# A change to a kernel

A Trainium2 kernel in Tile. Each change is traced through the code before it is run; then its result is given, and at the end why.

## The inputs

From the reference program:

~~~python
D_MODEL = 1024
BATCH = 1
SEQ = 1024
DEPTH = 1
DEC_BATCH = 1
DEC_SEQ = 1024
PAST_LEN = 128
N_META = 16
GRID_W = 64
HEAD_DIM = 64
N_Q_HEADS = 8
N_KV_HEADS = 2
ATTN_WIDTH = N_Q_HEADS * HEAD_DIM
KV_WIDTH = N_KV_HEADS * HEAD_DIM
LRU_WIDTH = D_MODEL - ATTN_WIDTH
LRU_BLOCKS = 8
LRU_BLOCK_W = LRU_WIDTH // LRU_BLOCKS
IN_WIDTH = ATTN_WIDTH + 2 * KV_WIDTH + 2 * LRU_WIDTH
CONV_W = 4
CONV_LEFT = 2
LRU_C = 8.0
ROPE_AXIS_DIM = HEAD_DIM // 2
ROPE_THETA = 10000.0
Q_BLOCK = 128
FFN_HIDDEN = -(-8 * D_MODEL // (3 * 256)) * 256
EPS = 1e-6
kernel_name = "hymba_griffin_axial_gqa_encoder"
_drawn_inputs = setup_inputs
def setup_inputs(seed: int = 0) -> dict:
    key = jax.random.key(seed)
    ks = jax.random.split(key, 24)
    f32 = jnp.float32
    nrm = lambda k, shape, scale: scale * jax.random.normal(k, shape, f32)
    gain = lambda k, shape: 1.0 + 0.02 * jax.random.normal(k, shape, f32)
    u = jax.random.uniform(ks[14], (DEPTH, 2, LRU_WIDTH), f32, minval=0.9, maxval=0.999)
    s = u ** (1.0 / LRU_C)
    lru_lam = jnp.log(s) - jnp.log1p(-s)
    return {
        "x_prompt": jax.random.normal(ks[0], (BATCH, SEQ, D_MODEL), f32),
        "x_sample": jax.random.normal(ks[1], (DEC_BATCH, DEC_SEQ, D_MODEL), f32),
        "meta_tokens": nrm(ks[2], (N_META, D_MODEL), 1.0),
        "norm_mix_g": gain(ks[3], (DEPTH, D_MODEL)),
        "w_in": nrm(ks[4], (DEPTH, D_MODEL, IN_WIDTH), D_MODEL ** -0.5),
        "q_norm_g": gain(ks[5], (DEPTH, HEAD_DIM)),
        "k_norm_g": gain(ks[6], (DEPTH, HEAD_DIM)),
        "conv_w": nrm(ks[7], (DEPTH, CONV_W, LRU_WIDTH), CONV_W ** -0.5),
        "conv_b": nrm(ks[8], (DEPTH, LRU_WIDTH), 0.01),
        "lru_w_a": nrm(ks[9], (DEPTH, 2, LRU_BLOCKS, LRU_BLOCK_W, LRU_BLOCK_W), LRU_BLOCK_W ** -0.5),
        "lru_b_a": nrm(ks[10], (DEPTH, 2, LRU_WIDTH), 0.01),
        "lru_w_x": nrm(ks[11], (DEPTH, 2, LRU_BLOCKS, LRU_BLOCK_W, LRU_BLOCK_W), LRU_BLOCK_W ** -0.5),
        "lru_b_x": nrm(ks[12], (DEPTH, 2, LRU_WIDTH), 0.01),
        "lru_lam": lru_lam,
        "attn_out_g": gain(ks[15], (DEPTH, ATTN_WIDTH)),
        "lru_out_g": gain(ks[16], (DEPTH, LRU_WIDTH)),
        "w_out": nrm(ks[17], (DEPTH, D_MODEL, D_MODEL), D_MODEL ** -0.5),
        "norm_ffn_g": gain(ks[18], (DEPTH, D_MODEL)),
        "w_gate_up": nrm(ks[19], (DEPTH, D_MODEL, 2 * FFN_HIDDEN), D_MODEL ** -0.5),
        "w_down": nrm(ks[20], (DEPTH, FFN_HIDDEN, D_MODEL), FFN_HIDDEN ** -0.5),
        "final_norm_g": gain(ks[21], (D_MODEL,)),
    }
def setup_inputs(seed=0):
    import zlib
    import numpy as np
    out = dict(_drawn_inputs(seed))
    spreads = {}
    factors = {'q_norm_g': 4.66,
     'k_norm_g': 4.675,
     'lru_b_a': 21.95,
     'lru_b_x': 8.0,
     'attn_out_g': 14.993,
     'lru_out_g': 15.025,
     'norm_ffn_g': 5.18,
     'final_norm_g': 7.489}
    for name, (base, spread) in spreads.items():
        noise = np.random.default_rng([zlib.crc32(name.encode()), seed]).standard_normal(out[name].shape)
        drawn = base * np.exp(spread * noise) if base else spread * noise
        out[name] = __import__('jax').numpy.asarray(drawn.astype(out[name].dtype))
    for name, factor in factors.items():
        out[name] = (out[name] * factor).astype(out[name].dtype)
    return out
~~~

## The kernel

This version passes the check below. Parts that the changes do not touch are left out, as marked.

~~~python
from contextlib import ExitStack
import concourse.bass as bass
import concourse.tile as tile
from concourse import mybir
from concourse._compat import with_exitstack
from concourse.masks import make_identity
F32 = mybir.dt.float32
F32R = mybir.dt.float32r
AF = mybir.ActivationFunctionType
ALU = mybir.AluOpType
AX = mybir.AxisListType
PSUM = bass.MemoryType.PSUM
P = 128
D = 1024
KD = D // P
NT = 1024
TT = NT // P
NM = 16
L = NT + NM
HD = 64
NH = 8
NKV = 2
LW = 512
CT = LW // P
# ... lines 25 to 32 left out
def hymba_kernel(ctx, tc, ins, outs, dbg=None):
    nc = tc.nc
    pe, act, dve, pool, sync = nc.tensor, nc.scalar, nc.vector, nc.gpsimd, nc.sync
    sb = ctx.enter_context(tc.tile_pool(name="sb", bufs=1))
    ctx.enter_context(tc.manual_schedule())
    def slot(tag, shape, dt=F32, name=None):
        return sb.tile(shape, dt, tag=tag, name=name or tag)
    def fv(ap):
        return ap.bitcast(F32)
    def dump(name, ap):
        if dbg is not None and name in dbg:
            sync.dma_start(out=dbg[name], in_=ap)
    idf = sb.tile([P, P], F32, name="idf")
    make_identity(nc, idf)
    ones2 = sb.tile([P, 2], F32, name="ones2")
    dve.memset(ones2, 1.0)
    onec = ones2[:, 0:1]
# ... lines 50 to 57 stand in the diff
    convb = sb.tile([P, CT], F32, name="convb")
    hb_a = sb.tile([P, 2, CT], F32, name="hb_a")
    hb_x = sb.tile([P, 2, CT], F32, name="hb_x")
    c2 = sb.tile([P, 2, CT], F32, name="c2")
    c2n = sb.tile([P, 2, CT], F32, name="c2n")
    c2d = sb.tile([P, 2, CT], F32, name="c2d")
    g_att = sb.tile([P, CT], F32, name="g_att")
    g_lru = sb.tile([P, CT], F32, name="g_lru")
    kmeta = sb.tile([NM, P], F32, name="kmeta")
# ... lines 67 to 86 stand in the diff
                for b in range(2):
                    c0 = a * 32 + b * 16
                    dve.tensor_tensor(
                        ropeS[nm][:, :, c0:c0 + 16],
                        rs[:, :, c0:c0 + 16],
# ... lines 92 to 110 stand in the diff
        dve.tensor_scalar(t, e, 2.0, None, ALU.add)
        dve.reciprocal(t, t)
        dve.tensor_tensor(t, t, e, ALU.mult)
        dve.tensor_tensor(t2, t, t, ALU.mult)
        dve.memset(acc, 1.0 / 19.0)
# ... lines 116 to 121 stand in the diff
        dve.tensor_scalar(c2, acc, -0.5 * LRU_C, None, ALU.mult)
        dve.tensor_scalar(c2n, acc, 0.5 * LRU_C, None, ALU.mult)
        dve.tensor_scalar(c2d, acc, -1.0 * LRU_C, None, ALU.mult)
    def rstd(src_ss, n, width, cols=1):
        ms = sm.tile([P, cols], F32, tag=f"ms{cols}", name="ms")
        pool.tensor_scalar(ms[:n], src_ss, 1.0 / width, EPS, ALU.mult, ALU.add)
        r = sm.tile([P, cols], F32, tag=f"rs{cols}", name="rs")
        pool.tensor_tensor(r[:n], ms[:n], negh[:n, :cols], ALU.pow)
        return r
    class WStream:
# ... lines 132 to 138 left out
        def load(self):
# ... lines 140 to 144 left out
            for dst, src in self.items[i]:
                sync.dma_start(out=raw[:, :, dst], in_=src)
            self.raw[i] = raw
        def split(self):
# ... lines 149 to 153 left out
            hi = slot(f"wh{i % 2}", [P, 4, 256], F32R, name="whi")
            lo = slot(f"wl{i % 2}", [P, 4, 256], F32R, name="wlo")
            act.copy(hi, raw)
            self.lo_eng(i).tensor_tensor(lo, raw, fv(hi), ALU.subtract)
            self.out[i] = (hi, lo)
        def prime(self, n_split=1):
            self.load()
            self.load()
            for _ in range(n_split):
                self.split()
        def take(self, i, ahead=True):
            if ahead:
                while self.n_split < min(i + 2, len(self.items)):
# ... lines 167 to 169 left out
    def wcols(w, kh, c0, n):
        return w[kh * 512:(kh + 1) * 512, c0:c0 + n].rearrange("(k p) c -> p k c", p=P)
    def mm3(out, lh, ll, rh, rl, first, last):
        pe.matmul(out, lhsT=lh, rhs=rh, start=first, stop=False)
        pe.matmul(out, lhsT=lh, rhs=rl, start=False, stop=False)
        pe.matmul(out, lhsT=ll, rhs=rh, start=False, stop=last)
        clock[0] += 3 * max(0.107, out.shape[-1] * 0.000422)
    clock = [0.0]
    tasks = []
    def pe_work(us):
        clock[0] += us
    def spawn(g, wait=0.0, front=False):
        tasks.insert(0 if front else len(tasks), [clock[0] + wait, g])
        return g
    def tick(us=0.0):
        clock[0] += us
        for e in list(tasks):
            if e[0] <= clock[0] + 1e-6:
                try:
                    e[0] = clock[0] + (next(e[1]) or 0.2)
                except StopIteration:
                    tasks.remove(e)
    def live(*gs):
        return any(e[1] is g for e in tasks for g in gs)
    def finish(*gs):
        while live(*gs):
            clock[0] = max(clock[0], min(e[0] for e in tasks))
            tick()
    def drain():
        finish(*[e[1] for e in tasks])
        if tasks:
# ... lines 201 to 204 left out
    S_Q = [f"s{i}" for i in range(4)]
    S_Z = [f"s{i}" for i in range(4, 8)]
    S_K, S_C, S_CH, S_CL, S_XIN, S_GW, S_GR = (f"s{i}" for i in range(10, 17))
    X4 = ["XH0", "XH1", "XL0", "XL1"]
    w_in = ins["w_in"][0]
    w_out = ins["w_out"][0]
    def norm_task(src, dst, g_b, n):
        ss = sm.tile([P, 1], F32, tag="ss", name="ss")
        act.activation(dst[:n], src[:n], AF.Square, accum_out=ss[:n])
        r = rstd(ss[:n], n, D)
        yield 1.5
        dve.scalar_tensor_tensor(dst[:n], src[:n], r[:n], g_b[:n], ALU.mult, ALU.mult)
    def trans_half(ps, tag, xn, xs, c0, n, hf):
        tp = ps.tile([P, 4, P], F32, tag=tag, name="tp")
        for i in range(4):
            k = hf * 4 + i
            pe.transpose(tp[:, i, :n], xn[:n, k * P:(k + 1) * P], idf[:n, :n])
            clock[0] += 0.109
        hi, lo = xs[hf][:, :, c0:c0 + n], xs[2 + hf][:, :, c0:c0 + n]
        act.copy(hi, tp[:, :, :n])
        dve.tensor_tensor(lo, tp[:, :, :n], fv(hi), ALU.subtract)
    class Trunk:
        pass
    def p1_begin(T, b):
        T.x = ins["x"][b]
        items = []
        for kh in range(2):
            items.append([(slice(0, 256), wcols(w_in, kh, 512, 256))])
        for ct in range(CT):
            for kh in range(2):
                items.append([
                    (slice(0, 128), wcols(w_in, kh, 768 + ct * P, P)),
                    (slice(128, 256), wcols(w_in, kh, 1280 + ct * P, P)),
                ])
        for qc in range(2):
            for kh in range(2):
                items.append([(slice(0, 256), wcols(w_in, kh, qc * 256, 256))])
        T.ws = WStream(items, lambda i: pool if 2 <= i < 10 else dve)
        T.xs = [slot(t, [P, 4, L], F32R, name="xs" + t) for t in X4]
# ... lines 244 to 257 stand in the diff
            while live(nx):
                yield
            if t + 1 < TT:
                nx = spawn(xnorm(T, t + 1))
            for hf in range(2):
                trans_half(ps, tag, T.xn[t], T.xs, NM + t * P, P, hf)
                yield gap
# ... lines 265 to 271 stand in the diff
        def xk(k):
# ... lines 273 to 293 stand in the diff
                C[:, :, None, :].to_broadcast([P, nt, H, HD]), ALU.mult)
            for t in range(nt):
                sl = slice(t * H * HD, (t + 1) * H * HD)
                xv = xnn[:, sl].rearrange("p (h a b c) -> p h a b c", a=2, b=2, c=16)
                sv = sq[:, sl].rearrange("p (h a b c) -> p h a b c", a=2, b=2, c=16)
                Sv = S[:, t].rearrange("p (a b c) -> p a b c", a=2, b=2)
                for bb in range(2):
# ... lines 301 to 314 stand in the diff
                kk = hf * 4 + k
                xh, xl = xk(kk)
                mm3(kp, xh[:, c0:c0 + n], xl[:, c0:c0 + n], wh[:, k, :], wl[:, k, :], kk == 0, kk == KD - 1)
        def kv_meta_post(kp):
# ... lines 319 to 325 stand in the diff
            dve.tensor_reduce(ss[:NM], tmp[:NM, 0:128].rearrange("p (h d) -> p h d", d=HD), AX.X, ALU.add)
            r = rstd(ss[:NM], NM, HD, NKV)
            yield 2.0
            for v in range(NKV):
                dve.scalar_tensor_tensor(
# ... lines 331 to 362 stand in the diff
                tick()
            spawn(kv_meta_post(kp))
        arena = slot("H", [P, 8192], name="arena")
        z = [slot(S_Z[ct], [P, NT], name=f"z{ct}") for ct in range(CT)]
        NB_ = L + NT
        la, lv, lw = (arena[:, i * NB_:(i + 1) * NB_] for i in range(3))
        ltr = [arena[:, 3 * NB_ + 512 * i:3 * NB_ + 512 * (i + 1)] for i in range(2)]
        gwr = slot(S_GR, [P, 4, P], name="gwr")
        pool.memset(gwr, 0.0)
        xin = slot(S_XIN, [P, L + 4], name="xin")
        pool.memset(xin[:, 0:2], 0.0)
        pool.memset(xin[:, L + 2:L + 3], 0.0)
        cs = slot(S_C, [P, L], name="c")
        ch = slot(S_CH, [P, L], F32R, name="ch")
        cl = slot(S_CL, [P, L], F32R, name="cl")
        gwt = slot(S_GW, [P, 2, 4, P], F32R, name="gwt")
        cnt = [0]
        def gw_load(ct):
            for e in range(2):
                for i, nm in enumerate(("lru_w_a", "lru_w_x")):
                    sync.dma_start(
                        out=gwr[e * 64:(e + 1) * 64, 2 * i:2 * i + 2, e * 64:(e + 1) * 64],
                        in_=ins[nm][0, :, 2 * ct + e].rearrange("d i j -> i d j"))
        def gate_task(ct, d, c0, c1):
            n = c1 - c0
            o = c0 if d == 0 else NT + c0
            if n == NM:
                tr = arena[:, 8192 - NM:]
# ... lines 391 to 394 left out
            for i, (dst, hb) in enumerate(((tr, hb_a), (v, hb_x))):
                gp = ps_t.tile([P, 512], F32, tag="t", name="gp")
                m = 2 * i + d
                mm3(gp[:, :n], gwt[:, 0, m, :], gwt[:, 1, m, :], ch[:, c0:c1], cl[:, c0:c1], True, True)
                act.activation(dst, gp[:, :n], AF.Tanh, scale=0.5, bias=hb[:, d, ct:ct + 1])
# ... lines 400 to 403 left out
            dve.scalar_tensor_tensor(v, v, 1.0, cs[:, c0:c1], ALU.add, ALU.mult)
            yield 2.4
            dve.scalar_tensor_tensor(w_, w_, 1.0, tr, ALU.add, ALU.mult)
        def conv_task(ct):
            act.copy(gwt[:, 0], gwr)
            pool.tensor_tensor(gwt[:, 1], gwr, fv(gwt[:, 0]), ALU.subtract)
            if ct + 1 < CT:
                gw_load(ct + 1)
            dve.tensor_scalar(cs, xin[:, 0:L], convw[:, ct, 0:1], convb[:, ct:ct + 1], ALU.mult, ALU.add)
            dve.scalar_tensor_tensor(cs, xin[:, 1:1 + L], convw[:, ct, 1:2], cs, ALU.mult, ALU.add)
            yield 1.5
            dve.scalar_tensor_tensor(cs, xin[:, 2:2 + L], convw[:, ct, 2:3], cs, ALU.mult, ALU.add)
            dve.scalar_tensor_tensor(cs, xin[:, 3:3 + L], convw[:, ct, 3:4], cs, ALU.mult, ALU.add)
# ... lines 417 to 419 left out
        def lru_task(ct):
            while ct and live(*live_g[ct - 1]):
                yield
            live_c[ct] = spawn(conv_task(ct))
            yield
            while live(live_c[ct]):
                yield
            act.copy(ch, cs)
# ... lines 428 to 430 left out
            for i, (d, c0, c1) in enumerate([(0, 0, NM), (0, NM, NM + 512), (0, NM + 512, L),
                                             (1, NM + 512, L), (1, NM, NM + 512)]):
                if ct and i == 0:
                    while live(live_f[ct - 1]):
                        yield
                if ct and i == 3:
                    while live(live_r[ct - 1]):
                        yield
                while i > 2 and live(live_g[ct][i - 2]):
                    yield
                live_g[ct].append(spawn(gate_task(ct, d, c0, c1)))
                if i:
                    yield 2.4
            while live(*live_g[ct]):
# ... lines 445 to 449 left out
            rec = sm.tile([P, NT], F32, tag="rope", name="rec", bufs=1)
            def fwd():
                dve.tensor_tensor(lv[:, sf], lv[:, sf], lw[:, sf], ALU.mult)
                dve.tensor_tensor_scan(lv[:, 0:NM], la[:, 0:NM], lv[:, 0:NM], 0.0, ALU.mult, ALU.add)
                yield 1.2
                dve.tensor_tensor_scan(rec, la[:, NM:L], lv[:, NM:L], lv[:, NM - 1:NM], ALU.mult, ALU.add)
            def rev():
# ... lines 457 to 459 left out
                dve.tensor_tensor_scan(lv[:, sr][:, ::-1], la[:, sr][:, ::-1], lv[:, sr][:, ::-1], 0.0,
                                       ALU.mult, ALU.add)
                yield 2.4
                pool.tensor_tensor(rec, rec, lv[:, sr], ALU.add)
            live_f[ct] = spawn(fwd())
            live_r[ct] = spawn(rev())
            yield
            while live(live_f[ct], live_r[ct], *live_z[ct]):
# ... lines 468 to 470 left out
        def gelu_task(ct, o, r0):
            t = z[ct][:, r0:r0 + 512]
            act.activation(t, o, AF.Square)
            dve.tensor_scalar(t, t, GELU_A, 1.0, ALU.mult, ALU.add)
            dve.tensor_tensor(t, o, t, ALU.mult)
            yield 1.8
            act.activation(t, t, AF.Tanh, scale=GELU_S)
# ... lines 478 to 486 stand in the diff
                for ai, (o, w0, c0, c1) in enumerate(accs):
                    for k in range(4):
                        kk = kh * 4 + k
                        xh, xl = xk(kk)
                        mm3(o, wh[:, k, w0:w0 + P], wl[:, k, w0:w0 + P], xh[:, c0:c1], xl[:, c0:c1],
                            kk == 0, kk == KD - 1)
                        if k == 1:
                            tick()
                    if kh == 1:
                        if ct:
                            conv_done(ct - 1)
                        if w0 == 0:
                            act.copy(xin[:, 2 + c0:2 + c1], o)
                            if ai == 0:
                                if b == 0:
                                    pool.tensor_copy(meta_lru[:, ct, :], xin[:, 2:2 + NM])
                                else:
                                    pool.tensor_copy(xin[:, 2:2 + NM], meta_lru[:, ct, :])
# ... lines 505 to 542 stand in the diff
        zsum = []
        def z_tasks():
            zw.extend(slot(t, [P, CT, NT], F32R, name="zw") for t in ("XH0", "XL0"))
            zs = slot(S_CH, [P, NT], name="zs")
            zq = slot(S_CL, [P, NT], name="zq")
            zsum.append(zs)
            for ct in range(CT):
                while live(lru_tasks[ct]):
                    yield
                act.mul(zw[0][:, ct], z[ct], g_lru[:, ct:ct + 1])
                dve.scalar_tensor_tensor(zw[1][:, ct], z[ct], g_lru[:, ct:ct + 1], fv(zw[0][:, ct]),
                                         ALU.mult, ALU.subtract)
                act.activation(zs if ct == 0 else zq, z[ct], AF.Square)
                if ct:
# ... lines 557 to 562 stand in the diff
            lru_tasks.append(spawn(lru_task(ct), 1.0))
        q_mm(0, 10)
        q_mm(1, 12)
        raws = []
        for ct in range(2):
            raw = slot(f"wr{ct % 2}", [P, D], name="woraw")
            sync.dma_start(out=raw, in_=w_out[LW + ct * P:LW + (ct + 1) * P, :])
            raws.append(raw)
        drain()
        dump(f"z{b}", z[0])
        wo = [slot(t, [P, CT, D], F32R, name="wL") for t in ("XH1", "XL1")]
        for ct in range(CT):
            act.copy(wo[0][:, ct], raws[ct])
            dve.tensor_tensor(wo[1][:, ct], raws[ct], fv(wo[0][:, ct]), ALU.subtract)
            if ct + 2 < CT:
                raw = slot(f"wr{ct % 2}", [P, D], name="woraw")
                sync.dma_start(out=raw, in_=w_out[LW + (ct + 2) * P:LW + (ct + 3) * P, :])
                raws.append(raw)
        h = slot("H", [P, TT, D], name="h")
        T.h = h
        for t in range(TT):
            sync.dma_start(out=h[:, t, :], in_=T.x[t * P:(t + 1) * P, :])
        st.close()
        T.zw, T.wo, T.zs = zw, wo, zsum[0]
    def attention(T, b):
        h, ktok, vst, qtok = T.h, T.ktok, T.vst, T.qtok
        st = ExitStack()
        ps_s = st.enter_context(tc.tile_pool(name="ps_s", bufs=1, space=PSUM))
        ps_t = st.enter_context(tc.tile_pool(name="ps_t2", bufs=2, space=PSUM))
        ps_v = st.enter_context(tc.tile_pool(name="ps_v", bufs=1, space=PSUM))
        ps_c = st.enter_context(tc.tile_pool(name="ps_c", bufs=1, space=PSUM))
        ps_d = st.enter_context(tc.tile_pool(name="ps_d2", bufs=1, space=PSUM))
        S = ps_s.tile([P, 3, 512], F32, name="S")
        dve.memset(S[:, 2, 346:348], NEG)
        kh_ = [slot(S_Z[v], [P, L], F32R, name=f"kh{v}") for v in range(NKV)]
        kl_ = [slot(S_Z[2 + v], [P, L], F32R, name=f"kl{v}") for v in range(NKV)]
        def k_prep():
            for c0 in (0, 512, 1024):
                n = min(512, L - c0)
                tp = ps_c.tile([P, 512], F32, tag="c", name="ktp")
                if n == 512:
                    for i in range(4):
                        pe.transpose(tp[:, i * P:(i + 1) * P], ktok[:, c0 // P + i, :], idf)
                else:
                    pe.transpose(tp[:, :NM], kmeta, idf[:NM, :NM])
                for v in range(NKV):
                    src = tp[v * HD:(v + 1) * HD, :n]
                    same = slice(v * HD, (v + 1) * HD)
                    other = slice((1 - v) * HD, (2 - v) * HD)
                    act.copy(kh_[v][same, c0:c0 + n], src)
                    act.copy(kh_[v][other, c0:c0 + n], src)
                    dve.tensor_tensor(kl_[v][same, c0:c0 + n], src, fv(kh_[v][same, c0:c0 + n]), ALU.subtract)
                    act.copy(kl_[v][other, c0:c0 + n], fv(kl_[v][same, c0:c0 + n]))
                    yield
        sp = ps_c.tile([P, TT, 2], F32, tag="c", name="sp")
        for t in range(TT):
            pe.matmul(sp[:, t, :], lhsT=T.zs[:, t * P:(t + 1) * P], rhs=ones2, start=True, stop=True)
        ssl = sm.tile([P, TT], F32, tag="ssl", name="ssl")
        dve.tensor_copy(ssl, sp[:, :, 0])
        rl = rstd(ssl, P, LW, TT)
        def out_block(ps, tag, aw, wt, t, hf, r, tmp=None, skip=-1):
            op = ps.tile([P, 512], F32, tag=tag, name="op")
            cs_ = slice(hf * 512, hf * 512 + 512)
            for ct in range(CT):
                a_h, a_l = aw(ct)
                mm3(op, a_h, a_l, wt[0][:, ct, cs_], wt[1][:, ct, cs_], ct == 0, ct == CT - 1)
                if ct < CT - 1 and ct != skip:
                    yield
            if tmp is None:
                dve.scalar_tensor_tensor(h[:, t, cs_], op, r, h[:, t, cs_], ALU.mult, ALU.add)
            else:
                act.mul(tmp[:, hf], op, r)
                pool.tensor_tensor(h[:, t, cs_], tmp[:, hf], h[:, t, cs_], ALU.add)
            yield
        def out_l(ps, tag, t):
            for hf in range(2):
                yield from out_block(ps, tag, lambda ct: (T.zw[0][:, ct, t * P:(t + 1) * P],
                                                          T.zw[1][:, ct, t * P:(t + 1) * P]),
                                     T.wo, t, hf, rl[:, t:t + 1])
        spawn(k_prep())
        for t in range(TT - 1):
            for i, _ in enumerate(out_l(ps_t, "t", t)):
# ... lines 645 to 690 left out
        def expo(j):
            nm = nm_t.pop(j)[:, 3:4]
# ... lines 693 to 721 left out
        def pv(hd):
# ... lines 723 to 737 left out
            dst = at_t[qb][keep, hh // 2, :]
# ... lines 739 to 765 left out
        T.n_x2 = 0
# ... lines 767 to 781 left out
        for j in range(-1, NSUB + 4):
# ... lines 783 to 801 left out
            next(filler, None)
# ... lines 803 to 808 left out
            tick(3.5)
            if j >= 4 and j % 2 == 0 and ((j - 4) // 2) % NH == NH - 1:
                filler = out_a((j - 4) // 2 // NH)
            if j == NSUB:
                T.g2 = sm.tile([P, D], F32, tag="rope", name="gffn", bufs=1)
                sync.dma_start(out=T.g2, in_=bcast_rows(ins["norm_ffn_g"][0]))
                spawn(x2norm(range(6)), 3.0)
        for _ in pvs:
            pass
        next(filler)
        T.ffn_begin()
        xs = T.x2s = [slot(t, [P, 4, NT], F32R, name="x2" + t) for t in ("XH0", None, "XL0", None) if t]
        early = []
        for _ in filler:
            tick()
            while len(early) < min(T.n_x2, 4):
                t = len(early)
                trans_half(ps_t, "t", x2[t], [xs[0], None, xs[1]], t * P, P, 0)
                early.append(t)
        spawn(x2norm(range(6, 8)))
        T.n_early = len(early)
        dump(f"h1{b}", h)
        st.close()
    def ffn(T, b, nxt):
        h = T.h
        out = outs[b]
        st = ExitStack()
        ps_g = st.enter_context(tc.tile_pool(name="ps_g", bufs=5, space=PSUM))
        ps_d = st.enter_context(tc.tile_pool(name="ps_d3", bufs=3, space=PSUM))
        ws = T.ws2
        xs = [T.x2s[0], slot("XH1", [P, 4, NT], F32R, name="x2XH1"), T.x2s[1], slot("XL1", [P, 4, NT], F32R, name="x2XL1")]
        def x2t(hf, ts):
            for t in ts:
                while T.n_x2 <= t:
                    clock[0] = max(clock[0], min(e[0] for e in tasks))
                    tick()
                trans_half(ps_d, "d", T.x2[t], xs, t * P, P, hf)
# ... lines 846 to 848 left out
        def wd_load(t):
            raw = slot((S_CH, S_CL)[t % 2], [P, D], name="wdraw")
            sync.dma_start(out=raw, in_=ins["w_down"][0, t * P:(t + 1) * P, :])
            if t % 3 == 1:
                both = slot("V", [P, 2, D], F32R, name="wdv")
                hi, lo = both[:, 0], both[:, 1]
            else:
                a_, b_ = ("s6", "s7") if t % 3 == 0 else (S_K, S_C)
                hi = slot(a_, [P, D], F32R, name="wdh")
                lo = slot(b_, [P, D], F32R, name="wdl")
            act.copy(hi, raw)
            pool.tensor_tensor(lo, raw, fv(hi), ALU.subtract)
            wd_t[t] = (hi, lo)
        def gu(t, side=iter(())):
            accs = [ps_g.tile([P, 512], F32, tag="g", name="gu") for _ in range(4)]
            ah = slot(f"s{2 * (t % 3)}", [P, NT], F32R, name="acth")
            al = slot(f"s{2 * (t % 3) + 1}", [P, NT], F32R, name="actl")
            for kh in range(2):
                wh, wl = ws.take(2 * t + kh)
                for i in range(4):
                    w0 = (i % 2) * P
                    c0 = (i // 2) * 512
                    for k in range(4):
                        kk = kh * 4 + k
                        mm3(accs[i], wh[:, k, w0:w0 + P], wl[:, k, w0:w0 + P],
                            xs[kh][:, k, c0:c0 + 512], xs[2 + kh][:, k, c0:c0 + 512], kk == 0, kk == KD - 1)
                        if k % 2:
                            next(side, None)
                    if kh == 1 and i % 2 == 1:
                        g, u = accs[i - 1], accs[i]
                        sg = slot(S_XIN if i == 1 else S_GW, [P, 2, 512], name="silu")
                        act.activation(sg[:, 0], g, AF.Tanh, scale=0.5)
                        dve.scalar_tensor_tensor(sg[:, 1], sg[:, 0], 1.0, g, ALU.add, ALU.mult)
                        dve.scalar_tensor_tensor(sg[:, 0], sg[:, 1], 0.5, u, ALU.mult, ALU.mult)
# ... lines 883 to 889 stand in the diff
                    cs_ = slice(hf * 512, hf * 512 + 512)
                    for i, ht in enumerate(ts):
                        ah, al = act_t[ht]
# ... lines 893 to 899 stand in the diff
            for hf in range(2):
                jk = ps_g.tile([P, 512], F32, tag="g", name="jk")
                act.activation(jk, h[:, t, hf * 512:hf * 512 + 512], AF.Square, accum_out=ss[:, hf:hf + 1])
            pool.tensor_tensor(ss[:, 0:1], ss[:, 0:1], ss[:, 1:2], ALU.add)
            r = rstd(ss[:, 0:1], P, D)
            yield 2.5
            dve.scalar_tensor_tensor(h[:, t, :], h[:, t, :], r, gf_b, ALU.mult, ALU.mult)
            sync.dma_start(out=out[t * P:(t + 1) * P, :], in_=h[:, t, :])
        for _ in x2t(0, range(T.n_early, 4)):
            pass
        side = chain(x2t(0, range(4, 8)), x2t(1, range(8)))
        for _ in range(2):
            next(side)
        gu(0, side)
        assert next(side, None) is None
# ... lines 915 to 917 left out
        gf_b = slot(S_GR, [P, D], name="gfin")
        sync.dma_start(out=gf_b, in_=bcast_rows(ins["final_norm_g"]))
        groups = [[t, t + 1] for t in range(0, NHT - 4, 2)] + [[NHT - 4], [NHT - 3, NHT - 2, NHT - 1]]
        nxt_gu = 2
        for i, g in enumerate(groups):
            while nxt_gu <= min(NHT - 1, g[-1] + 1):
# ... lines 924 to 926 left out
            if i + 1 < len(groups):
                for _ in down(g):
                    pass
        assert nxt_gu == NHT
        if nxt is not None:
            p1_begin(nxt, b + 1)
            sync.dma_start(out=nxt.g, in_=bcast_rows(ins["norm_mix_g"][0]))
            xload(nxt, 0)
            xload(nxt, 1)
# ... lines 936 to 938 left out
            spawn(xprep(nxt, ps_g, "g", 0.8))
        for t, hf in down(groups[-1]):
            tick()
            if hf == 1:
                spawn(final(t))
        drain()
        st.close()
    def ffn_stream(T):
        wgu = ins["w_gate_up"][0]
        items = []
        for t in range(NHT):
            for kh in range(2):
                items.append([
                    (slice(0, 128), wcols(wgu, kh, t * P, P)),
                    (slice(128, 256), wcols(wgu, kh, HID + t * P, P)),
                ])
        T.ws2 = WStream(items, lambda i: pool if i % 2 else dve)
        T.ws2.load()
        T.ws2.load()
        T.ws2.split()
    trunks = [Trunk(), Trunk()]
    for T in trunks:
        T.ffn_begin = lambda T=T: ffn_stream(T)
# ... lines 962 to 972 stand in the diff
    T.ws.load()
    for b in range(2):
        p1(trunks[b], b)
        attention(trunks[b], b)
        ffn(trunks[b], b, trunks[1] if b == 0 else None)
_INS = ['meta_tokens', 'norm_mix_g', 'w_in', 'q_norm_g', 'k_norm_g', 'conv_w', 'conv_b',
        'lru_w_a', 'lru_b_a', 'lru_w_x', 'lru_b_x', 'lru_lam', 'attn_out_g', 'lru_out_g', 'w_out',
        'norm_ffn_g', 'w_gate_up', 'w_down', 'final_norm_g']
def rope_tables():
    import numpy as np
    freqs = 10000.0 ** (-np.arange(0, 32, 2, dtype=np.float64) / 32.0)
    t = np.arange(NT)
# ... lines 985 to 989 left out
def build(inputs, dbg_shapes=None):
# ... lines 991 to 993 left out
    arrays, ins = {}, {}
# ... lines 995 to 998 left out
    xs = [put("in_x_prompt", inputs["x_prompt"]), put("in_x_sample", inputs["x_sample"])]
    ins["x"] = [a[0] for a in xs]
    for n in _INS:
        ins[n] = put("in_" + n, inputs[n])
    ins["rope"] = put("in_rope", rope_tables())
    outs = [nc.dram_tensor(f"out_{i}", (1, NT, D), F32, kind="ExternalOutput").ap()[0] for i in range(2)]
    dbg = {n: nc.dram_tensor(n, s, F32, kind="ExternalOutput").ap() for n, s in (dbg_shapes or {}).items()}
    with tile.TileContext(nc) as tc:
        hymba_kernel(tc, ins, outs, dbg)
# ... lines 1008 to 1013 left out
~~~

## The check

Each version is built for the chip and then run in the instruction-level simulator with its race detector on. The run must end, and the outputs must be finite and agree with the reference within bounds. A version can fail by a data race, a semaphore race, a deadlock, NaN or inf, wrong values, a read of memory that it has not written, or a refusal by the build. The simulator fills memory that was never written with NaN and refuses most reads of bytes that still belong to an earlier tile. Tile gives a tile its slot at its first write; tiles of one tag take their slots in the order in which the code first writes them, while other ready work may be reordered; a deadlock over slots is found when the kernel is built.

## Change 1, to the kernel above

~~~diff
--- before.py
+++ after.py
@@ -50,8 +50,8 @@
     negh = sb.tile([P, TT], F32, name="negh")
     dve.memset(negh, -0.5)
     sm = ctx.enter_context(tc.tile_pool(name="sm", bufs=4))
-    ropeC = {}
-    ropeS = {}
+    ropeC = {n: sb.tile([P, TT, HD], F32, name="ropeC" + n) for n in "qk"}
+    ropeS = {n: sb.tile([P, TT, HD], F32, name="ropeS" + n) for n in "qk"}
     gk_b = sb.tile([P, HD], F32, name="gk_b")
     meta_lru = sb.tile([P, CT, NM], F32, name="meta_lru")
     convw = sb.tile([P, CT, 4], F32, name="convw")
@@ -67,20 +67,20 @@
     vmeta = sb.tile([NM, NKV, P], F32R, name="vmeta")
     def bcast_rows(ap, n=P):
         return ap[None, :].to_broadcast([n, ap.shape[0]])
-    def setup_consts():
-        arena = slot("H", [P, 8192], name="setup")
+    def setup_rope():
+        arena = slot(S_Z[3], [P, 1024], name="setup")
+        arena2 = slot(S_Z[2], [P, 1024], name="setup2")
         gq_b = arena[:, 0:HD]
         act.dma_start(out=gq_b, in_=bcast_rows(ins["q_norm_g"][0]))
         act.dma_start(out=gk_b, in_=bcast_rows(ins["k_norm_g"][0]))
-        rc = arena[:, 512:1024].rearrange("p (t d) -> p t d", d=HD)
-        rs = arena[:, 1024:1536].rearrange("p (t d) -> p t d", d=HD)
+        rc = arena2[:, 0:512].rearrange("p (t d) -> p t d", d=HD)
+        rs = arena2[:, 512:1024].rearrange("p (t d) -> p t d", d=HD)
         act.dma_start(out=rc, in_=ins["rope"][0].rearrange("(t p) d -> p t d", p=P))
         act.dma_start(out=rs, in_=ins["rope"][1].rearrange("(t p) d -> p t d", p=P))
+        yield 5.0
         for nm, g, scale in (("q", gq_b, 0.125), ("k", gk_b, 1.0)):
             gs = arena[:, 128:192] if nm == "q" else arena[:, 192:256]
             dve.tensor_scalar(gs, g, scale, None, ALU.mult)
-            ropeC[nm] = sb.tile([P, TT, HD], F32, name="ropeC" + nm)
-            ropeS[nm] = sb.tile([P, TT, HD], F32, name="ropeS" + nm)
             dve.tensor_tensor(ropeC[nm], rc, gs[:, None, :].to_broadcast([P, TT, HD]), ALU.mult)
             gv = gs.rearrange("p (a b c) -> p a b c", a=2, b=2)
             for a in range(2):
@@ -92,19 +92,22 @@
                         gv[:, a, 1 - b, :][:, None, :].to_broadcast([P, TT, 16]),
                         ALU.mult,
                     )
+    def setup_lru():
+        arena = slot(S_GR, [P, 512], name="setup3")
         with nc.allow_non_contiguous_dma(reason="small per-channel parameters"):
             for j in range(4):
                 act.dma_start(out=convw[:, :, j], in_=ins["conv_w"][0, j].rearrange("(c p) -> p c", p=P))
             act.dma_start(out=convb, in_=ins["conv_b"][0].rearrange("(c p) -> p c", p=P))
             act.dma_start(out=g_att, in_=ins["attn_out_g"][0].rearrange("(c p) -> p c", p=P))
             act.dma_start(out=g_lru, in_=ins["lru_out_g"][0].rearrange("(c p) -> p c", p=P))
-            lam = arena[:, 2048:2056].rearrange("p (d c) -> p d c", d=2)
+            lam = arena[:, 256:264].rearrange("p (d c) -> p d c", d=2)
             for dst, nm in ((hb_a, "lru_b_a"), (hb_x, "lru_b_x"), (lam, "lru_lam")):
                 for d in range(2):
                     act.dma_start(out=dst[:, d, :], in_=ins[nm][0, d].rearrange("(c p) -> p c", p=P))
+        yield 14.0
         dve.tensor_scalar(hb_a, hb_a, 0.5, None, ALU.mult)
         dve.tensor_scalar(hb_x, hb_x, 0.5, None, ALU.mult)
-        w = lambda i: arena[:, 2056 + 8 * i:2064 + 8 * i].rearrange("p (d c) -> p d c", d=2)
+        w = lambda i: arena[:, 264 + 8 * i:272 + 8 * i].rearrange("p (d c) -> p d c", d=2)
         ab, e, t, t2, acc, mx = (w(i) for i in range(6))
         dve.scalar_tensor_tensor(ab, lam, -1.0, lam, ALU.mult, ALU.max)
         act.activation(e, ab, AF.Exp, scale=-1.0)
@@ -116,6 +119,7 @@
         for k in range(8, -1, -1):
             dve.tensor_tensor(acc, acc, t2, ALU.mult)
             dve.tensor_scalar(acc, acc, 1.0 / (2 * k + 1), None, ALU.add)
+            yield 0.6
         dve.tensor_tensor(acc, acc, t, ALU.mult)
         dve.tensor_scalar(mx, lam, -1.0, 0.0, ALU.mult, ALU.max)
         dve.scalar_tensor_tensor(acc, acc, 2.0, mx, ALU.mult, ALU.add)
@@ -244,14 +248,17 @@
         T.g = sm.tile([P, D], F32, tag="rope", name="gmix", bufs=1)
         T.xt = {}
         T.xn = {}
+        T.xt_tags = [S_CH, S_CL] + (S_Q[0:2] if b == 0 else [])
+        T.xn_tags = [S_XIN, S_GW] + (S_Q[2:4] if b == 0 else [])
+        T.nbuf = len(T.xt_tags)
     def xload(T, t):
-        T.xt[t] = slot((S_CH, S_CL)[t % 2], [P, D], name="xt")
+        T.xt[t] = slot(T.xt_tags[t % T.nbuf], [P, D], name="xt")
         sync.dma_start(out=T.xt[t], in_=T.x[t * P:(t + 1) * P, :])
     def xnorm(T, t):
-        T.xn[t] = slot((S_XIN, S_GW)[t % 2], [P, D], name="xn")
+        T.xn[t] = slot(T.xn_tags[t % T.nbuf], [P, D], name="xn")
         yield from norm_task(T.xt.pop(t), T.xn[t], T.g, P)
-        if t + 2 < TT:
-            xload(T, t + 2)
+        if t + T.nbuf < TT:
+            xload(T, t + T.nbuf)
     def xprep(T, ps, tag, gap):
         nx = spawn(xnorm(T, 0))
         for t in range(TT):
@@ -265,7 +272,7 @@
             T.ready = t + 1
     def p1(T, b):
         st = ExitStack()
-        ps_a = st.enter_context(tc.tile_pool(name="ps_a", bufs=1, space=PSUM))
+        ps_a = st.enter_context(tc.tile_pool(name="ps_a", bufs=3, space=PSUM))
         ps_t = st.enter_context(tc.tile_pool(name="ps_t", bufs=3, space=PSUM))
         ps_d = st.enter_context(tc.tile_pool(name="ps_d", bufs=2, space=PSUM))
         ws, xs = T.ws, T.xs
@@ -273,21 +280,26 @@
             return xs[k // 4][:, k % 4], xs[2 + k // 4][:, k % 4]
         ktok = slot(S_K, [P, TT, P], name="ktok")
         vst = slot("V", [P, TT, NKV, P], F32R, name="vst")
-        qtok = [slot(S_Q[i], [P, 2, 512], name=f"qtok{i}") for i in range(4)]
-        T.ktok, T.vst, T.qtok = ktok, vst, qtok
-        def norm_rope(ps, dst, C, S, nt, H, tmp):
+        qtok = T.qtok = []
+        T.ktok, T.vst = ktok, vst
+        def norm_rope(ps, dst, C, S, nt, H, tags, prev, done):
             n = nt * H * HD
+            act.activation(dst, ps, AF.Square)
+            ss = sm.tile([P, nt * H], F32, tag=f"ssh{nt * H}", name="ssh")
+            dve.tensor_reduce(ss.rearrange("p (t h) -> p t h", t=nt), dst.rearrange("p t (h d) -> p t h d", d=HD),
+                              AX.X, ALU.add)
+            r = rstd(ss, P, HD, nt * H)
+            yield 2.0 + 0.17 * nt * H
+            while live(*prev):
+                yield
+            tmp = slot(tags, [P, D], name="ropet")
             xnn, sq = tmp[:, 0:n], tmp[:, 512:512 + n]
-            act.activation(sq.rearrange("p (t d) -> p t d", t=nt), ps, AF.Square)
-            ss = sm.tile([P, nt * H], F32, tag=f"ssh{nt * H}", name="ssh")
-            dve.tensor_reduce(ss, sq.rearrange("p (h d) -> p h d", d=HD), AX.X, ALU.add)
-            r = rstd(ss, P, HD, nt * H)
-            yield 1.5 + 0.17 * nt * H
             for t in range(nt):
                 dve.tensor_tensor(
                     xnn[:, t * H * HD:(t + 1) * H * HD].rearrange("p (h d) -> p h d", d=HD),
                     ps[:, t, :].rearrange("p (h d) -> p h d", d=HD),
                     r[:, t * H:(t + 1) * H][:, :, None].to_broadcast([P, H, HD]), ALU.mult)
+            done.append(1)
             yield 0.4 * nt
             pool.tensor_tensor(
                 dst.rearrange("p t (h d) -> p t h d", d=HD), xnn.rearrange("p (t h d) -> p t h d", t=nt, d=HD),
@@ -301,14 +313,15 @@
                     pool.tensor_tensor(
                         sv[:, :, :, bb, :], xv[:, :, :, 1 - bb, :],
                         Sv[:, :, bb, :][:, None].to_broadcast([P, H, 2, 16]), ALU.mult)
-            pool.tensor_tensor(dst, dst, sq.rearrange("p (t d) -> p t d", t=nt), ALU.add)
+            yield 3.0 * n / 512
+            dve.tensor_tensor(dst, dst, sq.rearrange("p (t d) -> p t d", t=nt), ALU.add)
+        k_tasks, q_tasks, q_done = [], [], {}
         def kv_post(t, kp):
             vs = kp[:, 128:256].rearrange("p (v d) -> p v d", v=NKV)
             act.copy(vst[:, t, :, 0:HD], vs)
             dve.tensor_tensor(vst[:, t, :, HD:P], vs, fv(vst[:, t, :, 0:HD]), ALU.subtract)
             yield from norm_rope(kp[:, None, 0:128], ktok[:, t:t + 1, :], ropeC["k"][:, t:t + 1, :],
-                                 ropeS["k"][:, t:t + 1, :], 1, NKV,
-                                 slot(S_Z[t % 2], [P, D], name="ropek"))
+                                 ropeS["k"][:, t:t + 1, :], 1, NKV, S_Z[0], k_tasks[t - 1:t] if t else [], [])
         def kv_half(kp, c0, n, w, hf):
             wh, wl = w[hf]
             for k in range(4):
@@ -319,7 +332,7 @@
             vs = kp[:, 128:256].rearrange("p (v d) -> p v d", v=NKV)
             act.copy(vmeta[:, :, 0:HD], vs)
             dve.tensor_tensor(vmeta[:, :, HD:P], vs, fv(vmeta[:, :, 0:HD]), ALU.subtract)
-            tmp = slot(S_Z[2], [P, 512], name="ropem")
+            tmp = slot(S_Z[0], [P, 512], name="ropem")
             act.copy(tmp[:NM, 256:384], kp[:, 0:128])
             act.activation(tmp[:NM, 0:128], tmp[:NM, 256:384], AF.Square)
             ss = sm.tile([P, NKV], F32, tag="ssh2", name="ssh")
@@ -331,32 +344,40 @@
                     kmeta[:, v * HD:(v + 1) * HD], tmp[:NM, 256 + v * HD:256 + (v + 1) * HD],
                     r[:NM, v:v + 1], gk_b[:NM], ALU.mult, ALU.mult)
         w = [ws.take(0, False), ws.take(1, False)]
-        T.ready = 0 if b == 0 else TT
         def xm_task():
             xm = slot(S_C, [P, D], name="xm")
-            xmn = slot(S_GR, [P, D], name="xmn")
+            xmn = slot(S_Z[1], [P, D], name="xmn")
             sync.dma_start(out=xm[:NM], in_=ins["meta_tokens"])
             yield 3.0
             yield from norm_task(xm, xmn, T.g, NM)
             yield 1.5
             for hf in range(2):
                 trans_half(ps_t, "t", xmn, xs, 0, NM, hf)
-        xm = None
         if b == 0:
-            xp = spawn(xprep(T, ps_t, "t", 1.3))
-        for t in range(TT):
-            while T.ready <= t:
-                clock[0] = max(clock[0], min(e[0] for e in tasks))
-                tick()
-            if b == 0 and t == TT - 3:
-                xm = spawn(xm_task())
+            n0, n1 = xnorm(T, 0), xnorm(T, 1)
+            for g in (n0, n1, n0, n1):
+                next(g, None)
+            xm = spawn(xm_task(), 12.0)
+            rp, lr = spawn(setup_rope()), spawn(setup_lru())
+        for t in range(TT + 1):
+            if b == 0 and t + 2 < TT:
+                nx = spawn(xnorm(T, t + 2))
             kp = ps_d.tile([P, 256], F32, tag="d", name="kvp")
             for hf in range(2):
-                kv_half(kp, NM + t * P, P, w, hf)
+                if b == 0 and t < TT:
+                    trans_half(ps_t, "t", T.xn[t], xs, NM + t * P, P, hf)
                 tick()
-            spawn(kv_post(t, kp))
+                if t:
+                    kv_half(kp, NM + (t - 1) * P, P, w, hf)
+                tick()
+            if t:
+                if b == 0:
+                    finish(rp)
+                k_tasks.append(spawn(kv_post(t - 1, kp)))
+            if b == 0 and t < TT:
+                finish(nx)
         if b == 0:
-            finish(xm)
+            finish(xm, lr)
             kp = ps_d.tile([NM, 256], F32, tag="d", name="kvm")
             for hf in range(2):
                 kv_half(kp, 0, NM, w, hf)
@@ -478,9 +499,9 @@
             dve.scalar_tensor_tensor(t, t, 1.0, o, ALU.add, ALU.mult)
         lin_chunks = [(0, 348), (348, 694), (694, L)] if b == 0 else [(NM, NM + 512), (NM + 512, L)]
         def lru_mm(ct, wbase):
-            pin = ps_a.tile([P, 3, 512], F32, tag="a", name="pin")
+            pin = [ps_a.tile([P, 512], F32, tag="a", name="pin") for _ in lin_chunks]
             pg = [ps_d.tile([P, 512], F32, tag="d", name="pg") for _ in range(2)]
-            accs = [(pin[:, i, :c1 - c0], 0, c0, c1) for i, (c0, c1) in enumerate(lin_chunks)]
+            accs = [(pin[i][:, :c1 - c0], 0, c0, c1) for i, (c0, c1) in enumerate(lin_chunks)]
             accs += [(pg[i], 128, NM + 512 * i, NM + 512 * (i + 1)) for i in range(2)]
             for kh in range(2):
                 wh, wl = ws.take(wbase + kh)
@@ -505,38 +526,37 @@
                         else:
                             live_z.setdefault(ct, []).append(spawn(gelu_task(ct, o, c0 - NM)))
                     tick()
-        q_tasks = []
         def conv_done(ct):
             while ct not in live_c:
                 clock[0] = max(clock[0], min(e[0] for e in tasks))
                 tick()
             finish(live_c[ct])
         def q_mm(qc, wbase):
-            finish(*q_tasks)
-            pin = ps_a.tile([P, 3, 2, 256], F32, tag="a", name="qp")
-            pd = ps_d.tile([P, 2, 256], F32, tag="d", name="qp2")
-            banks = [pin[:, i] for i in range(3)] + [pd]
+            banks = []
             for kh in range(2):
                 wh, wl = ws.take(wbase + kh)
                 for t in range(TT):
+                    i = t // 2
+                    if kh == 0 and t % 2 == 0:
+                        while qc and not q_done[i]:
+                            clock[0] = max(clock[0], min(e[0] for e in tasks))
+                            tick()
+                        ps = ps_a if i < 3 else ps_d
+                        banks.append(ps.tile([P, 2, 256], F32, tag="a" if i < 3 else "d", name="qp"))
                     c0 = NM + t * P
                     for k in range(4):
                         kk = kh * 4 + k
                         xh, xl = xk(kk)
-                        mm3(banks[t // 2][:, t % 2, :], xh[:, c0:c0 + P], xl[:, c0:c0 + P], wh[:, k, :], wl[:, k, :],
+                        mm3(banks[i][:, t % 2, :], xh[:, c0:c0 + P], xl[:, c0:c0 + P], wh[:, k, :], wl[:, k, :],
                             kk == 0 and t % 2 == 0, kk == KD - 1 and t % 2 == 1)
-                    if t % 2 == 0:
-                        tick()
-                    if t % 2 == 1:
-                        if kh == 1:
-                            i = t // 2
-                            conv_done(CT - 1)
-                            if qc * 4 + i >= 2:
-                                finish(q_tasks[qc * 4 + i - 2])
-                            tmp = slot((S_XIN, S_GR)[i % 2], [P, D], name="ropeq")
-                            q_tasks.append(spawn(norm_rope(banks[i], qtok[i][:, :, qc * 256:(qc + 1) * 256],
-                                            ropeC["q"][:, t - 1:t + 1, :], ropeS["q"][:, t - 1:t + 1, :], 2, 4, tmp)))
-                        tick()
+                    if t % 2 == 1 and kh == 1:
+                        conv_done(CT - 1)
+                        q_done[qc * 4 + i] = []
+                        q_tasks.append(spawn(norm_rope(
+                            banks[i], qtok[i][:, :, qc * 256:(qc + 1) * 256], ropeC["q"][:, t - 1:t + 1, :],
+                            ropeS["q"][:, t - 1:t + 1, :], 2, 4, (S_XIN, S_GR)[i % 2],
+                            q_tasks[-2:-1], q_done[qc * 4 + i])))
+                    tick()
                 if qc == 1 and kh == 0:
                     spawn(z_tasks())
         zw = []
@@ -557,6 +577,7 @@
                     pool.tensor_tensor(zs, zs, zq, ALU.add)
                 yield
         lru_tasks = []
+        qtok.extend(slot(S_Q[i], [P, 2, 512], name=f"qtok{i}") for i in range(4))
         gw_load(0)
         for ct in range(CT):
             lru_mm(ct, 2 + 2 * ct)
@@ -883,7 +904,7 @@
                         act.copy(ah[:, c0:c0 + 512], sg[:, 0])
                         dve.tensor_tensor(al[:, c0:c0 + 512], sg[:, 0], fv(ah[:, c0:c0 + 512]), ALU.subtract)
             act_t[t] = (ah, al)
-        def down(ts):
+        def down(ts, tmps=None):
             for t in range(TT):
                 for hf in range(2):
                     op = ps_d.tile([P, 512], F32, tag="d", name="dn")
@@ -893,7 +914,12 @@
                         wh, wl = wd_t[ht]
                         mm3(op, ah[:, t * P:(t + 1) * P], al[:, t * P:(t + 1) * P], wh[:, cs_], wl[:, cs_],
                             i == 0, i == len(ts) - 1)
-                    dve.tensor_tensor(h[:, t, cs_], op, h[:, t, cs_], ALU.add)
+                    if tmps is None or hf == 0:
+                        dve.tensor_tensor(h[:, t, cs_], op, h[:, t, cs_], ALU.add)
+                    else:
+                        tmp = tmps[:, t % 2]
+                        act.copy(tmp, op)
+                        pool.tensor_tensor(h[:, t, cs_], tmp, h[:, t, cs_], ALU.add)
                     yield t, hf
         def final(t):
             ss = sm.tile([P, 2], F32, tag="ssf", name="ssf")
@@ -962,11 +988,12 @@
     T = trunks[0]
     p1_begin(T, 0)
     xload(T, 0)
+    sync.dma_start(out=T.g, in_=bcast_rows(ins["norm_mix_g"][0]))
     T.ws.load()
     xload(T, 1)
     T.ws.load()
-    act.dma_start(out=T.g, in_=bcast_rows(ins["norm_mix_g"][0]))
-    setup_consts()
+    xload(T, 2)
+    xload(T, 3)
     T.ws.split()
     T.ws.split()
     T.ws.load()
~~~

### Trace

1. Hunks in order.
 - ropeC and ropeS are allocated at the top, with the same shapes.
 - `setup_consts` splits into `setup_rope` (tags s7, s6) and `setup_lru` (tag S_GR), both generators.
 - `p1_begin`/`xload`/`xnorm` use four x slots and four xn slots for b=0 (s0..s3 added).
 - `ps_a` goes to bufs=3.
 - `norm_rope` squares into dst, takes its slot late, and does its final add on dve.
 - `kv_post` uses only `S_Z[0]` (s4), with a `prev` guard.
 - `kv_meta_post` moves its scratch from `S_Z[2]` to `S_Z[0]`; xmn moves to s5.
 - The p1 loop runs TT+1 trips, with transposes inline.
 - `pin` becomes one-bank tiles, one per entry of `lin_chunks` (three for b=0); `q_mm` takes banks one at a time.
 - qtok is allocated later; `down` gets an unused `tmps`; the startup loads are reordered.

2. PSUM. `ps_a` was one tile of 3×512 fp32, three banks; it is now 3 tiles of one bank. With `ps_t` 3 and `ps_d` 2 that makes 8 banks, the Trainium skill's count. For qc=1 a bank is reused only after `q_done[i]` is non-empty, so its last reader has been written by then. Each q bank opens with start at kk==0, t even; the odd t writes disjoint columns whose bits the opening matmul cleared, so it overwrites first.

3. Startup. `for g in (n0, n1, n0, n1): next(g, None)` runs both norms and then loads x 4 and 5 into S_CH and S_CL, whose readers (x 0 and 1) are already written. `T.g` has its DMA before that. Trip t spawns `xnorm(t+2)` and ends on `finish(nx)`, so `T.xn[t+2]` exists two trips early. Slots s2, s3 and S_XIN, S_GW rotate by 4 after their transposes. qtok takes s0..s3 after the loop, when x and xn are done.

4. Setup tiles. `finish(rp)` at t=1 comes before the first `kv_post`, so ropeC["k"] is written before it is read. `finish(xm, lr)` precedes gwr in S_GR. s5, s6 and s7 are free before z[1..3].

5. Tag s4: is it held by one task at a time? Among the k tasks, `while live(*prev): yield` precedes `tmp = slot(tags, ...)`, with prev the task before. Among the q tasks, `q_tasks[-2:-1]` names the last user of the same tag. `kv_meta_post` has no such guard before its `tmp = slot(S_Z[0], [P, 512], name="ropem")`. Whether `k_tasks[7]` is finished then depends on the clock.

6. Clock of the loop. A kv half costs 4×3×0.108 = 1.30, a half of transposes 0.44. t=2 starts at about 5.44 after `finish(rp)`, and a full trip is 3.47. xm starts at 12.37, resumes at 15.83 and 17.56, and transposes at 19.30, adding 0.87. So t=6 starts at 20.17 and t=8 at 27.10, and the last tick of t=8 is at C = 29.69. lr resumes at 14.53, 15.83, 17.56, 19.30, 21.90, 23.63, 25.36, 27.10 and 28.39 for its nine yields, and ends at 29.69. `finish(xm, lr)` therefore returns without advancing.

7. The k tasks at that point. k5 writes at the end of t=7 and ends in the tick at C. k6 comes next in the list, sees k5 gone, writes ropet at C, runs its pool part at C+1.3 and ends at C+2.6. k7 is spawned at C, runs its Square and rstd at C+1.3, and yields 2.0 + 0.34, so it is due at C+3.64.

8. `kv_meta_post` is spawned after two meta halves, at C+2.6. The next tick is in `lru_mm(0)` at k == 1, after two mm3 of 348 columns (0.88), at C+3.48. There k7 is not due, but the meta task is: `act.copy(tmp[:NM, 256:384], kp[:, 0:128])` first-writes ropem in s4, the reduce follows, and it yields 2.0, to C+5.48. The next tick comes after two more mm3 of 348 and two of 346, at C+5.24. Now k7 is due and k6 is gone, so it takes ropet in s4, and `dve.tensor_tensor(xnn...)` is its first write. The meta task's `dve.scalar_tensor_tensor(kmeta..., tmp[:NM, 256 + ...` comes a tick later, near C+7.0.

9. What that means for the slot. ropet cannot have s4 until ropem's last reader is done. That reader stands behind ropet's first write in the same DVE stream, as the code issues it under `tc.manual_schedule()`. The Trainium skill gives VectorE a strict FIFO queue. The write waits for the read, and the read waits behind the write: a cycle.

10. Does a small clock error remove it? If k7 were due at C+3.48, it would stand first in the list and write ropet. The meta task's `act.copy` would then wait for ropet's release, its dve `tensor_reduce` would wait on that copy, and k7's last `dve.tensor_tensor(dst, dst, sq...)`, which reads ropet, would stand behind the reduce. The cycle is there too. Only a finished k7 avoids it, and nothing calls finish on `k_tasks`. Before the change the meta scratch sat in s6, apart from the k slots s4 and s5, and the last add was on pool.

11. Could reordering rescue it? The meta reads do not depend on ropet, so a scheduler free to lift them above the blocked write would break the cycle. Under the manual schedule the written order is the likelier one, though the printed lines do not define it.

12. Remaining places. `norm_rope`'s dst as fp32 scratch on ScalarE and VectorE is legal. `down`'s new branch never runs, since no printed call passes tmps. In b=1, `k_tasks` is a fresh list and no meta task exists.

13. Weighing. One fault stands: ropem and ropet share s4 with interleaved lifetimes on the DVE stream, on the traced order and on its nearest alternative. No race arises from it, since the slot release orders the accesses. The forecast is a deadlock over slots, found at build; reordering of ready work is the main doubt.

Verdict before the run: it deadlocks (chance of passing: 23 in 100).

### Result

The version deadlocked.

~~~text
DeadlockException: Deadlock detected!
Tile ropet_809 (needed by I-810, InstTensorTensor from kernel.py::298) is waiting for a slot of tag 's4' of pool 'sb' (bufs=1); all of that tag's slots are held by ropem_794.
Tile wraw_869 (needed by I-870, InstDMACopy from kernel.py::150) is waiting for a slot of tag 'wr0' of pool 'sb' (bufs=1); all of that tag's slots are held by wraw_776.
Tile whi_865 (needed by I-867, InstTensorCopy from kernel.py::160) is waiting for a slot of tag 'wh0' of pool 'sb' (bufs=1); all of that tag's slots are held by whi_772.
Tile pg_771 (needed by I-853, InstMatmult from kernel.py::177) is waiting for a slot of tag 'd' of pool 'ps_d' (bufs=2); all of that tag's slots are held by kvp_659, pg_770.
If the tiles on a line above must be live at the same time, raise bufs= for their tag or give some of them another tag.
  line 1038, in kernel: nc, arrays = build(inputs)
  line 1033, in build: with tile.TileContext(nc) as tc:
~~~

## Trying a fix

Steps 5 to 9 found this fault. `ropet_809` is k7's tile, needed at I-810, the `xnn` product; `ropem_794` holds 's4' for the meta reads behind it. The 'wr0', 'wh0' and 'd' lines likely follow from it. A repair can give the two tiles separate tags; s5 is empty after `finish(xm, lr)`.

~~~diff
--- before.py
+++ after.py
@@ -333,5 +333,5 @@
             act.copy(vmeta[:, :, 0:HD], vs)
             dve.tensor_tensor(vmeta[:, :, HD:P], vs, fv(vmeta[:, :, 0:HD]), ALU.subtract)
-            tmp = slot(S_Z[0], [P, 512], name="ropem")
+            tmp = slot(S_Z[1], [P, 512], name="ropem")
             act.copy(tmp[:NM, 256:384], kp[:, 0:128])
             act.activation(tmp[:NM, 0:128], tmp[:NM, 256:384], AF.Square)
~~~

`ropem` follows `xmn` in s5, whose transposes are written before `finish(xm, lr)` returns, and `z[1]` is first written much later, in the gelu tasks of ct 1. k7 then takes s4 behind k6 only, and its read of `kp` frees the 'd' bank for the second `pg`. No space is added. The remaining doubt is a second slot cycle or a race later in the rewritten q part, which the build had not reached; it weighs little. Chance of passing: 84 in 100.

The patched version passed the check.

The run confirms that a separate tag for `ropem` removes the build's deadlock and that no fault hidden behind it shows; the patched version was not run on a chip. The patch cures the fault and adds no wait between the meta task and the k tasks. It gives up only the placing of the meta scratch in s4. No hunk of the change was tested alone.

## Why change 1 failed

The deciding rule is one slot per tag, because pool `sb` has bufs=1, held until the tile's last access, with the written order kept on an engine. The slot wait is in the message; the kept order is what the deadlock implies. On s4, `prev` chains only the k tasks. Before the change the meta scratch had s6, a tag that no k task used, so its yield of 2.0 could not put another task's write between its own first write and last read in one slot.

On a chip. The build stops while the instructions are being ordered, so no program exists and nothing reaches a chip.

The trace in hindsight. The forecast was right, with the right cause: step 8 found the interleaving and step 9 the cycle.

Step 8 is false in two places. "The next tick comes after two more mm3 of 348 and two of 346, at C+5.24" skips the tick that closes each accumulator: two more mm3 of 348 columns give C+4.36, where the last k task, due at C+3.64, takes ropet. "a tick later, near C+7.0" should be two ticks later, at C+6.11, the end of the second accumulator and the first tick after C+5.48. The order is unchanged. In step 10, "Only a finished k7 avoids it" is too strong: a meta task whose last read is written before k7's first write would avoid it too.

The message settles step 11's doubt: the meta read was not lifted above the blocked write. It also shows ropem as the holder, so step 10's reversed order did not occur, and no run tested it.

To carry over. When a change moves a scratch tile to a one-slot tag that another generator task also uses, check either that every user is chained to the one before it, or that no other user's first write can be issued between a task's first write and its last access. If neither holds, the waiting write can stand in an engine's stream ahead of an access that must come before the slot is freed.
